# A change to a kernel

A Trainium2 kernel in Tile. Each change is traced through the code before it is run; then its result is given, and at the end why.

## The inputs

From the reference program:

~~~python
D_MODEL = 1024
BATCH = 1
SEQ = 1024
DEPTH = 2
N_MIXERS = 4
RMS_EPS = 1e-6
NEG = -1e30
D_FF = -(-(8 * D_MODEL) // (3 * 256)) * 256
HEAD_DIM = 64
ATT_HEADS = D_MODEL // HEAD_DIM
ROPE_DIM = HEAD_DIM // 4
ROPE_THETA = 500000.0
S5_GROUP = 16
S5_GROUPS = D_MODEL // S5_GROUP
S5_STATE = 64
S5_DT_MIN = 1e-3
S5_DT_MAX = 1e-1
DIL_PATTERNS = ((128, 1), (512, 4), (2048, 16))
DIL_BLOCK = 128
HGRN_HEAD_DIM = 128
HGRN_HEADS = D_MODEL // HGRN_HEAD_DIM
HGRN_CHUNK = 64
MOBA_BLOCK = 256
MOBA_TOPK = 3
MOBA_Q_CHUNK = 32
kernel_name = "hybrid_s5_dilated_hgrn2_moba_trunk"
~~~

The reference program's inputs, by name, type and shape:

~~~text
x: float32 [1, 1024, 1024]
positions: int32 [1, 1024]
norm_mix: float32 [2, 1024]
norm_ffn: float32 [2, 1024]
norm_final: float32 [1024]
s5_a_re: float32 [1, 64, 64]
s5_a_im: float32 [1, 64, 64]
s5_log_dt: float32 [1, 64]
s5_b_re: float32 [1, 64, 64, 16]
s5_b_im: float32 [1, 64, 64, 16]
s5_c_re: float32 [1, 64, 16, 64]
s5_c_im: float32 [1, 64, 16, 64]
s5_d: float32 [1, 1024]
s5_w_glu: float32 [1, 1024, 2048]
s5_b_glu: float32 [1, 2048]
dil_w_qkv: float32 [1, 1024, 3072]
dil_w_o: float32 [1, 1024, 1024]
hgrn_w_in: float32 [0, 1024, 4096]
hgrn_lower_bound: float32 [2, 1024]
hgrn_norm: float32 [0, 128]
hgrn_w_o: float32 [0, 1024, 1024]
moba_w_qkv: float32 [0, 1024, 3072]
moba_w_o: float32 [0, 1024, 1024]
ffn_w_gate_up: float32 [2, 1024, 5632]
ffn_w_down: float32 [2, 2816, 1024]
~~~

## The kernel

This version passes the check below. Parts that the changes do not touch are left out, as marked.

~~~python
import math
from contextlib import ExitStack
import numpy as np
import concourse.bass as bass
import concourse.tile as tile
from concourse import mybir
F32 = mybir.dt.float32
F32R = mybir.dt.float32r
I32 = mybir.dt.int32
AF = mybir.ActivationFunctionType
ALU = mybir.AluOpType
PSUM = bass.MemoryType.PSUM
DRAM = bass.MemoryType.DRAM
D = 1024
S = 1024
NT = 8
DFF = 2816
NF = DFF // 128
HEADS = 16
EPS = 1e-6
NEG = -1e30
MAGIC = 12582912.0
LOG2E = 1.4426950408889634
LN2_HI = 0.693359375
LN2_LO = -2.12194440e-4
TWO_PI_1 = 6.28125
TWO_PI_2 = float(np.float32(2 * math.pi - 6.28125))
TWO_PI_3 = 2 * math.pi - 6.28125 - TWO_PI_2
PI_SAFE = 3.1415925
ROPE_THETA = 500000.0
def shape_constants():
    ident = np.eye(128, dtype=np.float32)
    i16 = np.tile(np.eye(16, dtype=np.float32), (8, 1))
    p = np.arange(128)[:, None]
    u = np.arange(1024)[None, :]
    delta = p + 896 - u
    c = ((delta >= 0) & (delta <= 128)).astype(np.float64)
    c += (delta >= 0) & (delta % 4 == 0) & (delta <= 512)
    c += (delta >= 0) & (delta % 16 == 0) & (delta <= 2048)
    lc = np.where(c > 0, 8.0 * np.log(np.maximum(c, 1.0)), NEG).astype(np.float32)
# ... lines 41 to 46 stand in the diff
    top = ExitStack()
    const = top.enter_context(tc.tile_pool(name="const", bufs=1))
    wpool = top.enter_context(tc.tile_pool(name="wpool", bufs=3))
    zpool = top.enter_context(tc.tile_pool(name="zpool", bufs=16))
    cnt = [0]
    def uid(s):
        cnt[0] += 1
        return f"{s}_{cnt[0]}"
    cur = {}
    def B4(name, dt=F32, shape=(128, 1024)):
        return cur["big"].tile(list(shape), dt, tag="b4", name=uid(name))
    def Z4(name, dt=F32, shape=(128, 1024)):
        return zpool.tile(list(shape), dt, tag="z4", name=uid(name))
    def T2(name, dt=F32, shape=(128, 512)):
        return cur["t2"].tile(list(shape), dt, tag="t2", name=uid(name))
    def dump(name, ap):
        if dbg is not None and name in dbg:
            nc.sync.dma_start(dbg[name], ap)
    def copy(o, i):
        A.activation(o, i, AF.Copy)
    cst = const.tile([128, 152], F32, name="cst")
    nc.sync.dma_start(cst, a["cst"])
    ident, i16, inv = cst[:, 0:128], cst[:, 128:144], cst[:, 144:152]
    vec = const.tile([128, 56], F32, name="vec")
# ... lines 71 to 76 left out
    def load_w(src, g=None, view=(8, 128)):
        raw = wpool.tile([128, 1024], F32, tag="raw", name=uid("wraw"), bufs=2)
        hi = whl.tile([128, 1024], F32R, tag="whi", name=uid("whi"), bufs=3)
        lo = whl.tile([128, 1024], F32R, tag="wlo", name=uid("wlo"), bufs=3)
        for dst, s in src:
            nc.sync.dma_start(dst(raw), s)
        if g is not None:
            r3 = raw.rearrange("p (k c) -> p k c", k=view[0])
            G.tensor_tensor(r3, r3, g.unsqueeze(2).to_broadcast([128, view[0], view[1]]), op=ALU.mult)
        copy(hi, raw)
        V.tensor_sub(lo, raw, hi.bitcast(F32))
        return hi, lo
    def w_cols(w, c0):
        return [(lambda r: r.rearrange("p (k c) -> p k c", k=8),
                 w[:, c0:c0 + 128].rearrange("(k p) c -> p k c", p=128))]
    def w_rows(w, k):
        return [(lambda r: r, w[k * 128:(k + 1) * 128, :])]
    def mm3(ps, lh, ll, rh, rl, first, last):
        T.matmul(ps, lh, rh, start=first, stop=False)
        T.matmul(ps, lh, rl, start=False, stop=False)
        T.matmul(ps, ll, rh, start=False, stop=last)
    def sincos(pool, shape, theta, tag):
        n = pool.tile(shape, F32, name=tag + "_n")
        V.tensor_scalar(n, theta, 1.0 / (2 * math.pi), MAGIC, op0=ALU.mult, op1=ALU.add)
        V.tensor_scalar(n, n, MAGIC, None, op0=ALU.subtract)
        for cst in (TWO_PI_1, TWO_PI_2, TWO_PI_3):
            V.scalar_tensor_tensor(theta, n, -cst, theta, op0=ALU.mult, op1=ALU.add)
        V.tensor_scalar(theta, theta, PI_SAFE, -PI_SAFE, op0=ALU.min, op1=ALU.max)
        V.scalar_tensor_tensor(n, theta, -1.0, theta, op0=ALU.mult, op1=ALU.max)
        co = pool.tile(shape, F32, name=tag + "_c")
        si = pool.tile(shape, F32, name=tag + "_s")
        A.activation(si, theta, AF.Sin)
        A.activation(co, n, AF.Sin, bias=halfpi, scale=-1.0)
        return co, si
    def exp_acc(pool, shape, x, tag):
        n = pool.tile(shape, F32, name=tag + "_n")
        r = pool.tile(shape, F32, name=tag + "_r")
        q = pool.tile(shape, F32, name=tag + "_q")
        e = pool.tile(shape, I32, name=tag + "_e")
        V.tensor_scalar(r, x, -87.0, 88.0, op0=ALU.max, op1=ALU.min)
        V.tensor_scalar(n, r, LOG2E, MAGIC, op0=ALU.mult, op1=ALU.add)
        V.tensor_scalar(n, n, MAGIC, None, op0=ALU.subtract)
        V.scalar_tensor_tensor(r, n, -LN2_HI, r, op0=ALU.mult, op1=ALU.add)
        V.scalar_tensor_tensor(r, n, -LN2_LO, r, op0=ALU.mult, op1=ALU.add)
        V.tensor_scalar(e, n, 127.0, 8388608.0, op0=ALU.add, op1=ALU.mult)
        V.tensor_scalar(q, r, 1.0 / 5040, None, op0=ALU.mult)
# ... lines 123 to 125 left out
        V.scalar_tensor_tensor(o, q, 1.0, e.bitcast(F32), op0=ALU.add, op1=ALU.mult)
        return o
    s5 = ExitStack()
    cur["big"] = s5.enter_context(tc.tile_pool(name="big5", bufs=25))
    sm = s5.enter_context(tc.tile_pool(name="sm", bufs=1))
# ... lines 131 to 173 left out
    for tl in (rho, bbd, kbuf, sst):
# ... lines 175 to 183 left out
    bglu, g_mix1, g_ffn, dsk, g_mix0 = vec[:, 0:16], vec[:, 16:24], (vec[:, 24:32], vec[:, 32:40]), vec[:, 40:48], vec[:, 48:56]
# ... lines 185 to 192 left out
    V.tensor_scalar(n0, n0, MAGIC, None, op0=ALU.subtract)
# ... lines 194 to 229 left out
    pt = sm.tile([128, 2, 4, 32], F32, name="pt")
    for lo_, n in ((1, 1), (2, 2), (4, 4)):
        src = pw[:, :, 1:1 + n]
        mr = pw[:, 0, lo_:lo_ + 1].to_broadcast([128, n, 32])
        mi = pw[:, 1, lo_:lo_ + 1].to_broadcast([128, n, 32])
        dst = pw[:, :, lo_ + 1:lo_ + 1 + n]
# ... lines 236 to 250 left out
        A.activation(junk, X[j], AF.Square, accum_out=ss[:, j:j + 1])
    V.tensor_scalar(ss, ss, 1.0 / D, EPS, op0=ALU.mult, op1=ALU.add)
    G.tensor_tensor(rs0, ss, mhalf, op=ALU.pow)
    tabs = [[None, None], [None, None]]
    def st_tab(h):
# ... lines 256 to 258 left out
        qs = slice(16 * h, 16 * h + 16)
# ... lines 260 to 263 left out
        for k in range(1, 6):
# ... lines 265 to 267 left out
            t1, t2 = tt[:, 0, :, :n], tt[:, 1, :, :n]
# ... lines 269 to 276 left out
    def st_ct():
# ... lines 278 to 285 left out
        pv = PT("pv")
# ... lines 287 to 301 left out
        for hf in range(2):
# ... lines 303 to 313 left out
        for hf in range(2):
# ... lines 315 to 319 left out
    def st_p(t):
        qs = slice(4 * t, 4 * t + 4)
# ... lines 322 to 339 left out
    def st_g(t):
        qs = slice(4 * t, 4 * t + 4)
# ... lines 342 to 352 left out
    def st_k(t):
        qs = slice(4 * t, 4 * t + 4)
# ... lines 355 to 373 left out
    def st_e(t):
        qs = slice(4 * t, 4 * t + 4)
# ... lines 376 to 386 left out
    def st_rot(t):
# ... lines 388 to 391 left out
        def ev(ri):
            return E[:, ri].rearrange("p q (s m) -> p q s m", s=2)
# ... lines 394 to 402 left out
    def st_s(t):
        qs = slice(4 * t, 4 * t + 4)
# ... lines 405 to 431 left out
    def st_y(t):
        sd, U, T0, GG = sst[t % 2], Us.pop(t), Ts.pop(t), Gs.pop(t)
        Y = pey.tile([128, 2, 4, 128], F32, tag="ey", name=uid("Y"))
        for e in range(2):
            for q in range(4):
                T.matmul(Y[:, e, q], U[:, 2 * q + e], T0[:, 2 * q + e], start=(q == 0), stop=False)
            for q in range(4):
                for ri in range(2):
                    T.matmul(Y[:, e, q], sd[64 * e:64 * e + 64, ri, q, 0:128],
                             GG[64 * e:64 * e + 64, ri, q].rearrange("p d c -> p (d c)"),
                             start=False, stop=(ri == 1 and q == 3))
        Z = B4("Z", shape=(128, 8, 4, 2, 16))
        for e in range(2):
            A.activation(Z[:, :, :, e].rearrange("m i q c -> m q i c"),
                         Y[:, e].rearrange("m q (i c) -> m q i c", c=16), AF.Gelu_apprx_tanh)
        Zs[t] = Z
    def st_z(t):
        Z = Zs.pop(t)
        zh = Z4(f"zh{t}", F32R)
        ps = []
        for hf in range(2):
            p = PT("pZ")
            for ii in range(4):
                T.transpose(p[:, ii * 128:(ii + 1) * 128], Z[:, 4 * hf + ii].rearrange("m q e c -> m (q e c)"), ident)
            copy(zh[:, 512 * hf:512 * hf + 512], p)
            ps.append(p)
        ZH.append(zh)
        Zp[t] = ps
    def st_zl(t):
        zl = Z4(f"zl{t}", F32R)
        for hf, p in enumerate(Zp.pop(t)):
            cs = slice(512 * hf, 512 * hf + 512)
            V.tensor_sub(zl[:, cs], p, ZH[t][:, cs].bitcast(F32))
        ZL.append(zl)
        dump(f"z{t}", ZH[t].bitcast(F32))
        dump(f"zl{t}", zl.bitcast(F32))
# ... lines 468 to 471 left out
    ms = tc.manual_schedule()
# ... lines 473 to 478 left out
    for t in range(NT + 2):
        if t < NT:
            st_rot(t)
        if t + 1 < NT:
            st_pt(t + 1)
        if t + 2 < NT:
            st_p(t + 2)
        if t < NT:
            st_k(t)
        if t + 1 < NT:
            st_e(t + 1)
        if t > 1:
            st_zl(t - 2)
        if t + 2 < NT:
            st_u(t + 2)
        if 0 < t <= NT:
            st_y(t - 1)
        if t < NT:
            st_s(t)
            st_t0(t)
        if 0 < t <= NT:
            st_z(t - 1)
        if t + 1 < NT:
            st_g(t + 1)
        if t == 2:
            st_tab(1)
        if t < 4:
            st_x(2 * t)
            st_x(2 * t + 1)
    ms.__exit__(None, None, None)
# ... lines 509 to 515 stand in the diff
    pm = ff.enter_context(tc.tile_pool(name="pm", bufs=8, space=PSUM))
    def PB(name):
        return pm.tile([128, 512], F32, tag="b", name=uid(name))
    def half(ap, hf):
        return ap[:, 512 * hf:512 * hf + 512]
    HH, HL = [], []
    acc = B4("acc0")
    accv = acc.rearrange("p (m i) -> p i m", i=8)
    for m in range(NT):
        ps = [[PB("glu") for _ in range(2)] for _ in range(2)]
        for vg in range(2):
            w = load_w(w_cols(a["s5_w_glu"][0], 1024 * vg + 128 * m))
            for hf in range(2):
                for k in range(NT):
                    ks = slice(128 * k, 128 * k + 128)
                    mm3(ps[hf][vg], w[0][:, ks], w[1][:, ks], half(ZH[k], hf), half(ZL[k], hf), k == 0, k == NT - 1)
        hh = B4(f"hh{m}", F32R)
        hl = hlp.tile([128, 1024], F32R, tag="hl", name=uid("hl"))
        xt = B4("xtl")
        nc.sync.dma_start(xt, xts[m])
        for hf in range(2):
            sg = T2("sg")
            A.activation(sg, ps[hf][1], AF.Sigmoid, bias=bglu[:, 8 + m:9 + m])
            V.scalar_tensor_tensor(sg, ps[hf][0], bglu[:, m:m + 1], sg, op0=ALU.add, op1=ALU.mult)
            V.tensor_add(sg, sg, half(xt, hf))
            sg3 = sg.rearrange("p (i m) -> p i m", i=4)
            hs = slice(4 * hf, 4 * hf + 4)
            hv = hh.rearrange("p (m i) -> p i m", i=8)[:, hs]
            lv = hl.rearrange("p (m i) -> p i m", i=8)[:, hs]
            copy(hv, sg3)
            V.tensor_sub(lv, sg3, hv.bitcast(F32))
            if m == 0:
                A.activation(accv[:, hs], sg3, AF.Square)
            else:
                A.activation(sg, sg, AF.Square)
                G.tensor_add(accv[:, hs], accv[:, hs], sg3)
        HH.append(hh)
        HL.append(hl)
        dump(f"h0_{m}", hh.bitcast(F32))
    def rstd_compact(acc, nm):
        p = PB("st")
        for b in range(8):
            T.matmul(p[:, b:b + 1], acc[:, 128 * b:128 * b + 128], ones_c, start=True, stop=True)
        ms = rpool.tile([128, 8], F32, name=nm + "_ms")
        V.tensor_scalar(ms, p[:, 0:8], EPS, None, op0=ALU.add)
        r = rpool.tile([128, 8], F32, name=nm + "_r")
        G.tensor_tensor(r, ms, mhalf, op=ALU.pow)
        return r
    def rstd_bcast(acc, nm):
        r = rstd_compact(acc, nm)
        rb = B4(nm + "rb")
        for hf in range(2):
            p = PB("rb")
            for b in range(4):
                c = 4 * hf + b
                T.matmul(p[:, 128 * b:128 * b + 128], r[:, c:c + 1].to_broadcast([128, 128]), ident, start=True, stop=True)
            copy(half(rb, hf), p)
        return rb
    def gate_up(layer, acc):
# ... lines 575 to 578 left out
        for m in range(NF):
            ps = [[PB("gu") for _ in range(2)] for _ in range(2)]
            for vg in range(2):
                ww = load_w(w_cols(w, DFF * vg + 128 * m), g)
                for hf in range(2):
                    for k in range(NT):
                        ks = slice(128 * k, 128 * k + 128)
                        mm3(ps[hf][vg], ww[0][:, ks], ww[1][:, ks], half(HH[k], hf), half(HL[k], hf), k == 0, k == NT - 1)
            if rb is None:
                rb = rstd_bcast(acc, f"ffn{layer}")
            hd = Z4(f"hid{layer}_{m}") if m < 16 else B4(f"hid{layer}_{m}")
            for hf in range(2):
                s_ = T2("s_")
                V.tensor_mul(s_, ps[hf][0], half(rb, hf))
                V.tensor_mul(half(hd, hf), ps[hf][1], half(rb, hf))
                A.activation(s_, s_, AF.Silu)
                G.tensor_mul(half(hd, hf), half(hd, hf), s_)
            hid.append(hd)
        return hid
    def split_half(src, hf):
        h_, l_ = T2("sh", F32R), T2("sl", F32R)
        copy(h_, half(src, hf))
        V.tensor_sub(l_, half(src, hf), h_.bitcast(F32))
        return h_, l_
    def down_feature(src, w, acc, tag):
        nk = len(src)
        for hf in range(2):
            ps = [PB("dn") for _ in range(8)]
            for k0 in range(0, nk, 2):
                ws_ = [load_w(w_rows(w, k)) for k in (k0, k0 + 1)]
                ss_ = [split_half(src[k], hf) for k in (k0, k0 + 1)]
                for m in range(NT):
                    for i in range(2):
                        k = k0 + i
                        mm3(ps[m], ws_[i][0][:, 128 * m:128 * m + 128], ws_[i][1][:, 128 * m:128 * m + 128],
                            ss_[i][0], ss_[i][1], k == 0, k == nk - 1)
            for m in range(NT):
                tmp = T2("dtmp")
                V.tensor_add(tmp, ps[m], half(HH[m], hf).bitcast(F32))
                V.tensor_add(tmp, tmp, half(HL[m], hf).bitcast(F32))
                copy(half(HH[m], hf), tmp)
                V.tensor_sub(half(HL[m], hf), tmp, half(HH[m], hf).bitcast(F32))
                if m == 0:
                    A.activation(half(acc, hf), tmp, AF.Square)
                else:
                    A.activation(tmp, tmp, AF.Square)
                    G.tensor_add(half(acc, hf), half(acc, hf), tmp)
                if hf == 1:
                    dump(f"{tag}_{m}", HH[m].bitcast(F32))
    hid = gate_up(0, acc)
    acc = B4("acc1")
    down_feature(hid, a["ffn_w_down"][0], acc, "h1")
    rs1 = rstd_compact(acc, "mix1")
# ... lines 632 to 641 stand in the diff
    nc.sync.dma_start(posi, a["positions"][0].rearrange("(t p) -> p t", p=128))
    posf = am.tile([128, 8], F32, name="posf")
    V.tensor_copy(posf, posi)
    th = am.tile([128, 8, 8], F32, name="th")
    V.tensor_mul(th, posf.unsqueeze(2).to_broadcast([128, 8, 8]), inv.unsqueeze(1).to_broadcast([128, 8, 8]))
    rc, rsn = sincos(am, [128, 8, 8], th, "rope")
    wqkv = a["dil_w_qkv"][0]
    O = [None] * 8
    def w_qk(p, kq):
        ks = slice(512 * kq, 512 * kq + 512)
        r = []
        for x in range(2):
            c0 = 1024 * x + 128 * p
            r.append((lambda rw, x=x: rw.rearrange("p (k x c) -> p k x c", k=4, x=2)[:, :, x],
                      wqkv[ks, c0:c0 + 128].rearrange("(k p) c -> p k c", p=128)))
        return r
    def w_v(p, kq):
        ks = slice(512 * kq, 512 * kq + 512)
        c0 = 2048 + 128 * p
        return [(lambda rw: rw.rearrange("p (k c) -> p k c", k=4),
# ... lines 662 to 811 stand in the diff
    identr = const.tile([128, 128], F32R, name="identr")
    copy(identr, ident)
    wd = a["ffn_w_down"][1]
    for hf in range(2):
        ps = [[PB("fin") for _ in range(2)] for _ in range(4)]
        for k0 in range(0, NF, 2):
            ws_ = [load_w(w_rows(wd, k)) for k in (k0, k0 + 1)]
            ss_ = [split_half(hid[k], hf) for k in (k0, k0 + 1)]
            for tt in range(4):
                ts_ = slice(128 * tt, 128 * tt + 128)
                for ch in range(2):
                    for i in range(2):
                        mm3(ps[tt][ch], ss_[i][0][:, ts_], ss_[i][1][:, ts_], half(ws_[i][0], ch), half(ws_[i][1], ch),
                            k0 + i == 0, False)
        for tt in range(4):
            t0 = 512 * hf + 128 * tt
            for k in range(NT):
                for hx in (HH, HL):
                    T.matmul(ps[tt][k // 4][:, 128 * (k % 4):128 * (k % 4) + 128], hx[k][:, t0:t0 + 128], identr,
                             start=False, stop=(hx is HL and k % 4 == 3))
            fs = rpool.tile([128, 4], F32, tag="fs", name=uid("fs"), bufs=2)
            for ch in range(2):
                jk = T2("jk")
                A.activation(jk, ps[tt][ch], AF.Square, accum_out=fs[:, ch:ch + 1])
            V.tensor_add(fs[:, 2:3], fs[:, 0:1], fs[:, 1:2])
            V.tensor_scalar(fs[:, 2:3], fs[:, 2:3], 1.0 / D, EPS, op0=ALU.mult, op1=ALU.add)
            G.tensor_tensor(fs[:, 3:4], fs[:, 2:3], mhalf[:, 0:1], op=ALU.pow)
            ot = B4("ot")
            for ch in range(2):
                V.scalar_tensor_tensor(half(ot, ch), ps[tt][ch], fs[:, 3:4], half(gf, ch), op0=ALU.mult, op1=ALU.mult)
            nc.sync.dma_start(out[0, t0:t0 + 128, :], ot)
    ff.close()
    top.close()
_INS = ["x", "positions", "norm_mix", "norm_ffn", "norm_final", "s5_a_re", "s5_a_im", "s5_log_dt", "s5_b_re",
        "s5_b_im", "s5_c_re", "s5_c_im", "s5_d", "s5_w_glu", "s5_b_glu", "dil_w_qkv", "dil_w_o", "ffn_w_gate_up",
        "ffn_w_down"]
def kernel(**inputs):
# ... lines 849 to 854 left out
    for name, arr in data.items():
        arrays[f"in_{name}_dram"] = arr
        aps[name] = nc.dram_tensor(f"in_{name}_dram", arr.shape, mybir.dt.from_np(arr.dtype), kind="ExternalInput").ap()
# ... lines 858 to 862 left out
~~~

## The check

Each version is built for the chip and then run in the instruction-level simulator with its race detector on. The run must end, and the outputs must be finite and agree with the reference within bounds. A version can fail by a data race, a semaphore race, a deadlock, NaN or inf, wrong values, a read of memory that it has not written, or a refusal by the build. The simulator fills memory that was never written with NaN and refuses most reads of bytes that still belong to an earlier tile. Tile gives a tile its slot at its first write; tiles of one tag take their slots in the order in which the code first writes them, while other ready work may be reordered; a deadlock over slots is found when the kernel is built.

## Change 1, to the kernel above

~~~diff
--- before.py
+++ after.py
@@ -41,6 +41,67 @@
     inv = (np.float32(ROPE_THETA) ** (-np.arange(0, 16, 2, dtype=np.float32) / np.float32(16))).astype(np.float32)
     inv = np.broadcast_to(inv[None, :], (128, 8))
     return {"cst": np.ascontiguousarray(np.concatenate([ident, i16, inv], axis=1)), "lc": lc}
+class Steps:
+    LAT = {"pe": 0.12, "act": 0.12, "dve": 0.1, "pool": 0.15, "sp": 3.0}
+    def __init__(self, slots):
+        self.free = dict(slots)
+        self.ops = []
+        self.chains = {}
+    def op(self, eng, cost, at, fn, deps=(), take=(), give=(), chain=None):
+        o = dict(eng=eng, cost=cost, at=at, fn=fn, n=len(deps), outs=[], take=list(take), give=list(give), ready=0.0,
+                 i=len(self.ops), chain=chain)
+        if chain:
+            self.chains.setdefault(chain, []).append(o)
+        for d in deps:
+            d["outs"].append(o)
+        self.ops.append(o)
+        return o
+    def run(self):
+        busy = {e: 0.0 for e in self.LAT}
+        waiting = {e: [o for o in self.ops if o["eng"] == e and o["n"] == 0] for e in busy}
+        gives = []
+        t, left = 0.0, len(self.ops)
+        while left:
+            for g in [g for g in gives if g[0] <= t]:
+                gives.remove(g)
+                for r in g[1]:
+                    self.free[r] += 1
+            moved = False
+            for e in busy:
+                if busy[e] > t:
+                    continue
+                best = None
+                for o in waiting[e]:
+                    if o["chain"] and self.chains[o["chain"]][0] is not o:
+                        continue
+                    if o["ready"] <= t and all(self.free[r] >= o["take"].count(r) for r in o["take"]):
+                        if best is None or (o["at"], o["i"]) < (best["at"], best["i"]):
+                            best = o
+                if best is None:
+                    continue
+                moved = True
+                left -= 1
+                waiting[e].remove(best)
+                if best["chain"]:
+                    self.chains[best["chain"]].pop(0)
+                for r in best["take"]:
+                    self.free[r] -= 1
+                best["fn"]()
+                busy[e] = t + best["cost"]
+                end = busy[e] + self.LAT[e]
+                if best["give"]:
+                    gives.append((end, best["give"]))
+                for d in best["outs"]:
+                    d["n"] -= 1
+                    d["ready"] = max(d["ready"], end)
+                    if d["n"] == 0:
+                        waiting[d["eng"]].append(d)
+            if not moved:
+                nxt = [b for b in busy.values() if b > t] + [g[0] for g in gives] + \
+                      [o["ready"] for w in waiting.values() for o in w if o["ready"] > t]
+                assert nxt, [(o["eng"], o["at"], o["take"]) for w in waiting.values() for o in w]
+                t = min(nxt)
+        self.end = t
 def trunk(tc, a, out, dbg=None):
     nc = tc.nc
     V, A, G, T = nc.vector, nc.scalar, nc.gpsimd, nc.tensor
@@ -509,7 +570,7 @@
     s5.close()
     whl = top.enter_context(tc.tile_pool(name="whl", bufs=3))
     cur["big"] = top.enter_context(tc.tile_pool(name="big", bufs=16))
-    cur["t2"] = top.enter_context(tc.tile_pool(name="t2p", bufs=5))
+    cur["t2"] = top.enter_context(tc.tile_pool(name="t2p", bufs=6))
     hlp = top.enter_context(tc.tile_pool(name="hlp", bufs=8))
     rpool = top.enter_context(tc.tile_pool(name="rpool", bufs=1))
     ff = ExitStack()
@@ -632,10 +693,10 @@
     ff.close()
     at = ExitStack()
     am = at.enter_context(tc.tile_pool(name="am", bufs=1))
-    pqk = at.enter_context(tc.tile_pool(name="pqk", bufs=1, space=PSUM))
+    pqk = at.enter_context(tc.tile_pool(name="pqk", bufs=2, space=PSUM))
     psc = at.enter_context(tc.tile_pool(name="psc", bufs=2, space=PSUM))
     ptp = at.enter_context(tc.tile_pool(name="ptp", bufs=2, space=PSUM))
-    pov = at.enter_context(tc.tile_pool(name="pov", bufs=1, space=PSUM))
+    pov = at.enter_context(tc.tile_pool(name="pov", bufs=2, space=PSUM))
     lc = B4("lc")
     nc.sync.dma_start(lc, a["lc"])
     posi = am.tile([128, 8], I32, name="posi")
@@ -662,150 +723,301 @@
                  wqkv[ks, c0:c0 + 256].rearrange("(k p) c -> p k c", p=128))]
     vt = {}
     qkst = {}
-    def proj256(ws_, tau):
-        p = pqk.tile([128, 512], F32, tag="qk", name=uid("pqk"))
+    sch = Steps({"z": 16, "s": 5, "nat": 2, "t2": 4, "tx": 2, "raw": 2, "w": 3, "sc": 2, "pt": 2, "po": 2, "qk": 2, "mx": 6})
+    op = sch.op
+    ACT_, DVE_, POOL_, PE_, SP_ = "act", "dve", "pool", "pe", "sp"
+    def c_act(n, psum=1, ap=0):
+        return 0.093 + 0.00083 * n + 0.051 * psum + 0.093 * ap
+    def c_dve(n):
+        return 0.065 + 0.00104 * n
+    def weights(at_, parts):
+        src, g = parts
+        t = {}
+        def dma():
+            t["raw"] = wpool.tile([128, 1024], F32, tag="raw", name=uid("wraw"), bufs=2)
+            for dst, s in src:
+                nc.sync.dma_start(dst(t["raw"]), s)
+        def scale():
+            r3 = t["raw"].rearrange("p (k c) -> p k c", k=4)
+            G.tensor_tensor(r3, r3, g.unsqueeze(2).to_broadcast([128, 4, 256]), op=ALU.mult)
+        def hi():
+            t["hi"] = whl.tile([128, 1024], F32R, tag="whi", name=uid("whi"), bufs=3)
+            copy(t["hi"], t["raw"])
+        def lo():
+            t["lo"] = whl.tile([128, 1024], F32R, tag="wlo", name=uid("wlo"), bufs=3)
+            V.tensor_sub(t["lo"], t["raw"], t["hi"].bitcast(F32))
+        o = op(SP_, 0.5 * len(src), at_ - 14, dma, take=["raw"])
+        o = op(POOL_, 1.85, at_ - 8, scale, [o])
+        o = op(ACT_, c_act(1024, 0), at_ - 3, hi, [o], take=["w"])
+        o = op(DVE_, c_dve(1024), at_ - 2, lo, [o], give=["raw"])
+        return t, o
+    def project(ws_, tau, at_, span, first, deps, give, prefix):
+        t = {}
         ts_ = slice(128 * tau, 128 * tau + 128)
-        for k in range(NT):
-            w = ws_[k // 4]
-            cs = slice(256 * (k % 4), 256 * (k % 4) + 256)
-            mm3(p[:, 0:256], HH[k][:, ts_], HL[k][:, ts_], w[0][:, cs], w[1][:, cs], k == 0, k == NT - 1)
-        return p
-    def stage_v(p):
-        ws_ = [load_w(w_v(p, kq), g_mix1[:, 4 * kq:4 * kq + 4], (4, 256)) for kq in range(2)]
-        tl = [Z4(f"v{p}_{i}", F32R, (128, 8, 2, 64)) for i in range(4)]
+        last = None
+        for c in range(4):
+            def mm(c=c):
+                if c == 0:
+                    t["p"] = pqk.tile([128, 256], F32, tag="qk", name=uid("pqk"))
+                for k in (2 * c, 2 * c + 1):
+                    w = ws_[k // 4][0]
+                    cs = slice(256 * (k % 4), 256 * (k % 4) + 256)
+                    mm3(t["p"][:, 0:256], HH[k][:, ts_], HL[k][:, ts_], w["hi"][:, cs], w["lo"][:, cs], k == 0, k == NT - 1)
+            d = [ws_[c // 2][1]] + ([last] if last else [])
+            g_ = give if c % 2 == 1 else []
+            last = op(PE_, 0.66, at_ + span * c / 4, mm, d, take=["qk"] if c == 0 else [], give=g_, chain="qk")
+        return t, last
+    def v_group(p, a0, a1):
+        ws_ = [weights(a0, (w_v(p, kq), g_mix1[:, 4 * kq:4 * kq + 4])) for kq in range(2)]
+        tl = [{} for _ in range(4)]
+        span = (a1 - a0) / 8
+        ends = []
         for tau in range(8):
-            ps = proj256(ws_, tau)
+            at_ = a0 + span * tau
+            t, l = project(ws_, tau, at_, span, tau == 0, [], ["w"] if tau == 7 else [], f"v{p}")
+            prev = None
             for i in range(4):
-                src = ps[:, 64 * i:64 * i + 64]
-                A.activation(tl[i][:, tau, 0], src, AF.Copy, scale=rs1[:, tau:tau + 1])
-                V.scalar_tensor_tensor(tl[i][:, tau, 1], src, rs1[:, tau:tau + 1], tl[i][:, tau, 0].bitcast(F32),
-                                       op0=ALU.mult, op1=ALU.subtract)
+                def hi(i=i, tau=tau, t=t):
+                    if tau == 0:
+                        tl[i]["v"] = Z4(f"v{p}_{i}", F32R, (128, 8, 2, 64))
+                    A.activation(tl[i]["v"][:, tau, 0], t["p"][:, 64 * i:64 * i + 64], AF.Copy, scale=rs1[:, tau:tau + 1])
+                def lo(i=i, tau=tau, t=t):
+                    V.scalar_tensor_tensor(tl[i]["v"][:, tau, 1], t["p"][:, 64 * i:64 * i + 64], rs1[:, tau:tau + 1],
+                                           tl[i]["v"][:, tau, 0].bitcast(F32), op0=ALU.mult, op1=ALU.subtract)
+                h_ = op(ACT_, 0.2, at_ + span, hi, [l], take=["z"] if tau == 0 else [])
+                prev = op(DVE_, 0.2, at_ + span, lo, [h_] + ([prev] if prev else []), give=["qk"] if i == 3 else [])
+            ends.append(prev)
         for i in range(4):
-            vt[2 * p + i] = tl[i]
-    def stage_qk(p):
-        ws_ = [load_w(w_qk(p, kq), g_mix1[:, 4 * kq:4 * kq + 4], (4, 256)) for kq in range(2)]
-        nat = [B4(f"nat{p}{i}", shape=(128, 4, 4, 64)) for i in range(2)]
-        for tau in range(8):
-            ps = proj256(ws_, tau)
-            A.activation(nat[tau // 4][:, tau % 4].rearrange("t h d -> t (h d)"), ps[:, 0:256], AF.Copy,
-                         scale=rs1[:, tau:tau + 1])
+            vt[2 * p + i] = (tl[i], ends)
+    def qk_pair(p, a0, a1):
+        ws_ = [weights(a0, (w_qk(p, kq), g_mix1[:, 4 * kq:4 * kq + 4])) for kq in range(2)]
+        span = (a1 - a0) / 8
+        nat = [{}, {}]
+        t_ = {}
+        done = {}
         for hf in range(2):
-            tl = nat[hf]
-            rp = T2("rp", shape=(128, 4, 4, 4, 8))
-            cb = rc[:, 4 * hf:4 * hf + 4].unsqueeze(2).to_broadcast([128, 4, 4, 8])
-            sb = rsn[:, 4 * hf:4 * hf + 4].unsqueeze(2).to_broadcast([128, 4, 4, 8])
-            x1, x2 = tl[:, :, :, 0:8], tl[:, :, :, 8:16]
-            G.tensor_mul(rp[:, 0], x1, cb)
-            G.tensor_mul(rp[:, 1], x2, sb)
-            G.tensor_mul(rp[:, 2], x2, cb)
-            G.tensor_mul(rp[:, 3], x1, sb)
-            G.tensor_sub(x1, rp[:, 0], rp[:, 1])
-            G.tensor_add(x2, rp[:, 2], rp[:, 3])
-        Q = [B4(f"Q{p}{h}", F32R) for h in range(2)]
-        KH = [B4(f"KH{p}{h}", F32R) for h in range(2)]
-        KL = Z4(f"KL{p}", F32R)
-        for hf in range(2):
+            evs = []
+            for tau in range(4 * hf, 4 * hf + 4):
+                at_ = a0 + span * tau
+                t, l = project(ws_, tau, at_, span, tau == 0, [], ["w"] if tau == 7 else [], f"q{p}")
+                def ev(t=t, tau=tau, hf=hf):
+                    if tau % 4 == 0:
+                        nat[hf]["n"] = B4(f"nat{p}{hf}", shape=(128, 4, 4, 64))
+                    A.activation(nat[hf]["n"][:, tau % 4].rearrange("t h d -> t (h d)"), t["p"][:, 0:256], AF.Copy,
+                                 scale=rs1[:, tau:tau + 1])
+                evs.append(op(ACT_, c_act(256, 1, 1), at_ + span, ev, [l], take=["nat"] if tau % 4 == 0 else [], give=["qk"]))
+            at_ = a0 + span * 4 * (hf + 1)
+            r = op(POOL_, 1.9, at_ - 2, lambda hf=hf: rope(nat[hf]["n"], hf), evs, take=["tx"], give=["tx"])
             cs = slice(512 * hf, 512 * hf + 512)
             for x in range(2):
-                pt_ = ptp.tile([128, 512], F32, tag="pt", name=uid("ptqk"))
+                h = {}
+                def tr(x=x, hf=hf, h=h):
+                    h["p"] = ptp.tile([128, 512], F32, tag="pt", name=uid("ptqk"))
+                    for b in range(4):
+                        T.transpose(h["p"][:, 128 * b:128 * b + 128],
+                                    nat[hf]["n"][:, b, 2 * x:2 * x + 2].rearrange("t h d -> t (h d)"), ident)
+                def evq(x=x, hf=hf, h=h, cs=cs, i=0):
+                    own, oth = slice(64 * i, 64 * i + 64), slice(64 - 64 * i, 128 - 64 * i)
+                    if x == 0:
+                        if hf == 0:
+                            t_["Q", i] = Z4(f"Q{p}{i}", F32R)
+                        copy(t_["Q", i][own, cs], h["p"][own])
+                    else:
+                        if hf == 0:
+                            t_["KH", i] = Z4(f"KH{p}{i}", F32R)
+                        copy(t_["KH", i][own, cs], h["p"][own])
+                        copy(t_["KH", i][oth, cs], h["p"][own])
+                def evl(x=x, hf=hf, h=h, cs=cs, i=0):
+                    own, oth = slice(64 * i, 64 * i + 64), slice(64 - 64 * i, 128 - 64 * i)
+                    if x == 0:
+                        V.tensor_sub(t_["Q", i][oth, cs], h["p"][own], t_["Q", i][own, cs].bitcast(F32))
+                    else:
+                        if hf == 0 and i == 0:
+                            t_["KL"] = Z4(f"KL{p}", F32R)
+                        V.tensor_sub(t_["KL"][own, cs], h["p"][own], t_["KH", i][own, cs].bitcast(F32))
+                o1 = op(PE_, 0.44, at_, tr, [r], take=["pt"] + (["z"] * (2 + x) if hf == 0 else []), give=["nat"] if x == 1 else [])
+                prev = None
+                for i in range(2):
+                    o2 = op(ACT_, c_act(512) * (1 + x), at_ + 0.1, lambda f=evq, i=i: f(i=i), [o1])
+                    prev = op(DVE_, c_dve(512), at_ + 0.1, lambda f=evl, i=i: f(i=i), [o2] + ([prev] if prev else []),
+                              give=["pt"] if i == 1 else [])
+                    done[hf, x, i] = [o2, prev]
+        qkst[p] = (t_, done)
+    def unit(p, h, gq, a_s, a_t, a_e, last_of_head, pair):
+        qk, done = qkst[p]
+        own = slice(64 * h, 64 * h + 64)
+        vv, vends = vt[2 * p + h]
+        qdeps = [o for hf in range(1 + gq // 2) for x in range(2) for o in done[hf, x, h]]
+        blk = [{}, {}]
+        exps = []
+        for b in range(2):
+            i = 2 * gq + b
+            n = 128 * (i + 1)
+            t = blk[b]
+            def sc(t=t, n=n, i=i):
+                t["sc"] = psc.tile([128, 1024], F32, tag="sc", name=uid("sc"))
+                qs = slice(128 * i, 128 * i + 128)
+                for c0 in range(0, n, 512):
+                    w = min(512, n - c0)
+                    T.matmul(t["sc"][:, c0:c0 + w], qk["Q", h][:, qs], qk["KH", h][:, c0:c0 + w], start=True, stop=False)
+                    T.matmul(t["sc"][:, c0:c0 + w], qk["Q", h][own, qs], qk["KL"][own, c0:c0 + w], start=False, stop=True)
+            def mask(t=t, n=n, i=i):
+                t["s"] = B4("s_")
+                t["mx"] = am.tile([128, 2], F32, tag="mx", name=uid("mx"), bufs=6)
+                V.tensor_tensor_reduce(t["s"][:, 0:n], t["sc"][:, 0:n], lc[:, 896 - 128 * i:1024], op0=ALU.add, op1=ALU.max,
+                                       scale=1.0, scalar=-3.0e38, accum_out=t["mx"][:, 0:1])
+                V.tensor_scalar(t["mx"][:, 1:2], t["mx"][:, 0:1], -0.125, None, op0=ALU.mult)
+            def ex(t=t, n=n, i=i):
+                if "den" not in pair:
+                    pair["den"] = am.tile([128, 2, 8], F32, tag="den", name=uid("den"), bufs=2)
+                A.activation(t["s"][:, 0:n], t["s"][:, 0:n], AF.Exp, bias=t["mx"][:, 1:2], scale=0.125,
+                             accum_out=pair["den"][:, h, i:i + 1])
+            give = []
+            if last_of_head and b == 1:
+                give = ["z"] * (2 if h == 0 else 3)
+            o = op(PE_, 0.000422 * 2 * n + 0.02, a_s + 0.01 * b, sc, qdeps, take=["sc"], give=give, chain="sc")
+            o = op(DVE_, c_dve(n) + 0.13, a_s + 0.5, mask, [o], take=["s", "mx"], give=["sc"], chain="mask")
+            exps.append(op(ACT_, c_act(n, 0, 1) + 0.09, a_s + 1, ex, [o], give=["mx"]))
+            pair.setdefault("exps", []).append(exps[-1])
+        po = {}
+        pvl = None
+        for jp in range(gq + 1):
+            diag = jp == gq
+            t = {}
+            at_ = a_t + (a_e - a_t) * jp / (gq + 1)
+            def tr(t=t, jp=jp, diag=diag):
+                t["p"] = ptp.tile([128, 2, 2, 128], F32, tag="pt", name=uid("ptp"))
+                for jj in range(2):
+                    for ii in range(2):
+                        if diag and jj == 1 and ii == 0:
+                            continue
+                        j = 2 * jp + jj
+                        T.transpose(t["p"][:, jj, ii], blk[ii]["s"][:, 128 * j:128 * j + 128], ident)
+            rg = ((0, slice(0, 256)), (1, slice(128, 256))) if diag else ((slice(0, 2), slice(0, 256)),)
+            def hi(t=t, rg=rg, diag=diag):
+                t["ph"] = T2("ph", F32R, (128, 2, 256))
+                ptf = t["p"].rearrange("p a b c -> p a (b c)")
+                for jj, cs in rg:
+                    copy(t["ph"][:, jj, cs], ptf[:, jj, cs])
+                if diag and gq == 0:
+                    A.activation(t["ph"][:, 1, 0:128], ident, AF.Copy, scale=0.0)
+            def lo(t=t, rg=rg, diag=diag):
+                t["pl"] = T2("pl", F32R, (128, 2, 256))
+                ptf = t["p"].rearrange("p a b c -> p a (b c)")
+                for jj, cs in rg:
+                    V.tensor_sub(t["pl"][:, jj, cs], ptf[:, jj, cs], t["ph"][:, jj, cs].bitcast(F32))
+                if diag and gq == 0:
+                    V.tensor_sub(t["pl"][:, 1, 0:128], ident, ident)
+            def pv(t=t, jp=jp, diag=diag):
+                if jp == 0:
+                    po["p"] = pov.tile([128, 256], F32, tag="po", name=uid("po"))
+                v, pp_ = vv["v"], po["p"]
+                for jj in ((1, 0) if diag and gq > 0 else (0, 1)):
+                    j = 2 * jp + jj
+                    cs = slice(128, 256) if diag and jj == 1 and gq > 0 else slice(0, 256)
+                    fin = diag and jj == (0 if gq > 0 else 1)
+                    mms = [(pp_[0:64, cs], v[:, j, 0], t["pl"][:, jj, cs]),
+                           (pp_[:, cs], v[:, j].rearrange("k a d -> k (a d)"), t["ph"][:, jj, cs])]
+                    if j == 0:
+                        mms.reverse()
+                    for x, (o_, l_, r_) in enumerate(mms):
+                        T.matmul(o_, l_, r_, start=(j == 0 and x == 0), stop=(fin and x == 1))
+            give = []
+            if diag:
+                give = ["s", "s"]
+            o1 = op(PE_, 0.109 * (3 if diag else 4), at_, tr, exps, take=["pt"], give=give, chain="tr")
+            o2 = op(ACT_, c_act(512) + (0.15 if diag else 0) + (0.2 if diag and gq == 0 else 0), at_ + 0.1, hi, [o1], take=["t2", "t2"], chain="hi")
+            o3 = op(DVE_, c_dve(512) + (0.15 if diag and gq == 0 else 0), at_ + 0.2, lo, [o2], give=["pt"])
+            give = ["t2", "t2"]
+            if last_of_head and diag:
+                give = give + ["z"]
+            pvl = op(PE_, 0.44, at_ + 0.3, pv, [o3] + ([pvl] if pvl else []) + [e for e in vends[:2 * jp + 2]],
+                     take=["po"] if jp == 0 else [], give=give, chain="pv")
+        ol = {}
+        def cl():
+            if "o" not in pair:
+                pair["o"] = Z4(f"o{p}")
+            ol["t"] = T2("ol")[0:64, 0:256]
+            copy(ol["t"], po["p"][64:128])
+        def add():
+            V.tensor_add(pair["o"][own, 256 * gq:256 * gq + 256], po["p"][0:64], ol["t"])
+        tk = ["tx"] if "opened" in pair else ["tx", "z"]
+        pair["opened"] = True
+        o = op(ACT_, c_act(256), a_e, cl, [pvl], take=tk)
+        pair.setdefault("adds", []).append(op(DVE_, c_dve(256), a_e, add, [o], give=["po", "tx"]))
+    def finish(p, at_, pair):
+        t = {}
+        def rec():
+            t["rd"] = am.tile([128, 2, 8], F32, tag="rd", name=uid("rd"), bufs=2)
+            V.reciprocal(t["rd"], pair["den"])
+        r = op(DVE_, 0.12, at_, rec, pair["exps"])
+        last = []
+        for hf in range(2):
+            def wide(hf=hf):
+                t["w", hf] = T2("rdw", shape=(128, 4, 2, 64))
+                V.tensor_copy(t["w", hf], t["rd"][:, :, 4 * hf:4 * hf + 4].rearrange("q h b -> q b h").unsqueeze(3)
+                              .to_broadcast([128, 4, 2, 64]))
+            def bc(hf=hf):
+                t["p", hf] = ptp.tile([128, 512], F32, tag="pt", name=uid("prd"))
                 for b in range(4):
-                    T.transpose(pt_[:, 128 * b:128 * b + 128],
-                                nat[hf][:, b, 2 * x:2 * x + 2].rearrange("t h d -> t (h d)"), ident)
-                for h in range(2):
-                    own = slice(64 * h, 64 * h + 64)
-                    oth = slice(64 - 64 * h, 128 - 64 * h)
-                    if x == 0:
-                        copy(Q[h][own, cs], pt_[own])
-                        V.tensor_sub(Q[h][oth, cs], pt_[own], Q[h][own, cs].bitcast(F32))
-                    else:
-                        copy(KH[h][own, cs], pt_[own])
-                        copy(KH[h][oth, cs], pt_[own])
-                if x == 1:
-                    for h in range(2):
-                        own = slice(64 * h, 64 * h + 64)
-                        V.tensor_sub(KL[own, cs], pt_[own], KH[h][own, cs].bitcast(F32))
-        qkst[p] = (Q, KH, KL)
-    def stage_attn(p):
-        Q, KH, KL = qkst.pop(p)
-        o = Z4(f"o{p}")
-        O[p] = o
-        for h in range(2):
-            own = slice(64 * h, 64 * h + 64)
-            v = vt.pop(2 * p + h)
-            den = am.tile([128, 8], F32, tag="den", name=uid("den"), bufs=2)
-            pos = [None] * 8
-            for gq in range(4):
-                for i in (2 * gq, 2 * gq + 1):
-                    n = 128 * (i + 1)
-                    qs = slice(128 * i, 128 * i + 128)
-                    sc = psc.tile([128, 1024], F32, tag="sc", name=uid("sc"))
-                    for c0 in range(0, n, 512):
-                        w = min(512, n - c0)
-                        T.matmul(sc[:, c0:c0 + w], Q[h][:, qs], KH[h][:, c0:c0 + w], start=True, stop=False)
-                        T.matmul(sc[:, c0:c0 + w], Q[h][own, qs], KL[own, c0:c0 + w], start=False, stop=True)
-                    s_ = B4("s_")
-                    mx = am.tile([128, 2], F32, tag="mx", name=uid("mx"), bufs=4)
-                    V.tensor_tensor_reduce(s_[:, 0:n], sc[:, 0:n], lc[:, 896 - 128 * i:1024], op0=ALU.add, op1=ALU.max,
-                                           scale=1.0, scalar=-3.0e38, accum_out=mx[:, 0:1])
-                    V.tensor_scalar(mx[:, 1:2], mx[:, 0:1], -0.125, None, op0=ALU.mult)
-                    A.activation(s_[:, 0:n], s_[:, 0:n], AF.Exp, bias=mx[:, 1:2], scale=0.125, accum_out=den[:, i:i + 1])
-                    pos[i] = s_
-                po = pov.tile([128, 256], F32, tag="po", name=uid("po"))
-                nj = 2 * gq + 2
-                for jp in range(gq + 1):
-                    pt_ = ptp.tile([128, 2, 2, 128], F32, tag="pt", name=uid("ptp"))
-                    diag = jp == gq
-                    for jj in range(2):
-                        for ii in range(2):
-                            if diag and jj == 1 and ii == 0:
-                                continue
-                            j = 2 * jp + jj
-                            T.transpose(pt_[:, jj, ii], pos[2 * gq + ii][:, 128 * j:128 * j + 128], ident)
-                    ph, pl = T2("ph", F32R, (128, 2, 256)), T2("pl", F32R, (128, 2, 256))
-                    ptf = pt_.rearrange("p a b c -> p a (b c)")
-                    if diag:
-                        rg = [(0, slice(0, 256)), (1, slice(128, 256))]
-                        for jj, cs in rg:
-                            copy(ph[:, jj, cs], ptf[:, jj, cs])
-                            V.tensor_sub(pl[:, jj, cs], ptf[:, jj, cs], ph[:, jj, cs].bitcast(F32))
-                    else:
-                        copy(ph, ptf)
-                        V.tensor_sub(pl, ptf, ph.bitcast(F32))
-                    if diag and gq == 0:
-                        for t_ in (ph, pl):
-                            A.activation(t_[:, 1, 0:128], ident, AF.Copy, scale=0.0)
-                    for jj in ((1, 0) if diag and gq > 0 else (0, 1)):
-                        j = 2 * jp + jj
-                        cs = slice(128, 256) if diag and jj == 1 and gq > 0 else slice(0, 256)
-                        fin = diag and jj == (0 if gq > 0 else 1)
-                        mms = [(po[0:64, cs], v[:, j, 0], pl[:, jj, cs]),
-                               (po[:, cs], v[:, j].rearrange("k a d -> k (a d)"), ph[:, jj, cs])]
-                        if j == 0:
-                            mms.reverse()
-                        for x, (o_, l_, r_) in enumerate(mms):
-                            T.matmul(o_, l_, r_, start=(j == 0 and x == 0), stop=(fin and x == 1))
-                rd = am.tile([128, 2], F32, tag="rd", name=uid("rd"), bufs=2)
-                V.reciprocal(rd, den[:, 2 * gq:2 * gq + 2])
-                pr = ptp.tile([128, 512], F32, tag="pt", name=uid("prd"))
-                for ii in range(2):
-                    T.matmul(pr[:, 128 * ii:128 * ii + 128], rd[:, ii:ii + 1].to_broadcast([128, 128]), ident, start=True, stop=True)
-                rdb = am.tile([64, 256], F32, tag="rdb", name=uid("rdb"), bufs=1)
-                copy(rdb, pr[0:64, 0:256])
-                ol = am.tile([64, 256], F32, tag="ol", name=uid("ol"), bufs=1)
-                copy(ol, po[64:128])
-                V.tensor_add(ol, po[0:64], ol)
-                V.tensor_mul(o[own, 256 * gq:256 * gq + 256], ol, rdb)
+                    T.matmul(t["p", hf][:, 128 * b:128 * b + 128],
+                             t["w", hf][:, b].rearrange("q h d -> q (h d)"), ident, start=True, stop=True)
+            def mul(hf=hf):
+                V.tensor_mul(half(pair["o"], hf), half(pair["o"], hf), t["p", hf])
+            o = op(DVE_, 0.6, at_, wide, [r] + pair["adds"], take=["tx"])
+            o = op(PE_, 0.87, at_, bc, [o] + last, take=["pt"], give=["tx"])
+            last = [op(DVE_, c_dve(512), at_ + 0.1, mul, [o] + last, give=["pt"])]
+        def put():
+            nc.sync.dma_start(os_[p], pair["o"])
+            dump(f"o{p}", pair["o"])
+        op(SP_, 0.5, at_, put, last, give=["z"])
+    def rope(tl, hf):
+        rp = T2("rp", shape=(128, 4, 4, 4, 8))
+        cb = rc[:, 4 * hf:4 * hf + 4].unsqueeze(2).to_broadcast([128, 4, 4, 8])
+        sb = rsn[:, 4 * hf:4 * hf + 4].unsqueeze(2).to_broadcast([128, 4, 4, 8])
+        x1, x2 = tl[:, :, :, 0:8], tl[:, :, :, 8:16]
+        G.tensor_mul(rp[:, 0], x1, cb)
+        G.tensor_mul(rp[:, 1], x2, sb)
+        G.tensor_mul(rp[:, 2], x2, cb)
+        G.tensor_mul(rp[:, 3], x1, sb)
+        G.tensor_sub(x1, rp[:, 0], rp[:, 1])
+        G.tensor_add(x2, rp[:, 2], rp[:, 3])
+    os_ = top.enter_context(tc.tile_pool(name="osp", bufs=1, space=DRAM)).tile([8, 128, 1024], F32, name="osp")
+    ORDER = (0, 1, 2, 3)
+    PL = 60.0
+    qk_pair(0, -42, -21)
+    v_group(0, -21, 0)
     for p in range(8):
-        if p % 2 == 0:
-            stage_v(p)
-        stage_qk(p)
-        stage_attn(p)
-        dump(f"o{p}", O[p])
+        b0 = PL * p
+        if p < 7:
+            if p % 2 == 0:
+                qk_pair(p + 1, b0 + 2, b0 + 50)
+            else:
+                qk_pair(p + 1, b0 - 2, b0 + 25)
+                v_group(p + 1, b0 + 27, b0 + 54)
+        pair = {}
+        starts, pos = [], 0.0
+        for s in range(8):
+            starts.append(b0 + PL * pos / 8)
+            pos += 1
+        starts.append(b0 + PL)
+        for s in range(8):
+            d = PL / 8
+            unit(p, s // 4, ORDER[s % 4], starts[s] - 1.5 * d, starts[s], starts[s + 1], s % 4 == 3, pair)
+        finish(p, b0 + PL + 2, pair)
+    with tc.manual_schedule():
+        sch.run()
+    if dbg is not None:
+        print('SCHED', sch.end)
     at.close()
     ff = ExitStack()
     pm = ff.enter_context(tc.tile_pool(name="pm2", bufs=8, space=PSUM))
     acc = B4("acc2")
-    down_feature(O, a["dil_w_o"][0], acc, "h2")
+    src = []
+    for p in range(8):
+        src.append(Z4("osrc"))
+        nc.sync.dma_start(src[p], os_[p])
+    down_feature(src, a["dil_w_o"][0], acc, "h2")
     hid = gate_up(1, acc)
     gf = B4("gf")
     nc.sync.dma_start(gf, a["norm_final"].unsqueeze(0).to_broadcast([128, 1024]))
~~~

### Trace

1. The hunks in order.
 - `Steps`: a host-side list scheduler with counted resources and chains.
 - `t2p`: `bufs` 5 to 6, one more 2 KiB slot per partition.
 - `pqk`: `bufs` 1 to 2. `pov`: `bufs` 1 to 2. `psc` and `ptp` stay at 2.
 - The attention body becomes ops: `weights`, `project`, `v_group`, `qk_pair`, `unit`, `finish`, `rope`. The tag `qk` shrinks from [128, 512] to [128, 256]. Q and KH move from `B4` to `Z4`. `rdb` and the `am` tile `ol` go. `den` and `rd` grow to [128, 2, 8], and `mx` goes to `bufs=6`.
 - A DRAM tile `osp` carries each `o`, and `Z4("osrc")` reads it back.

2. `Steps.run`. Each op is appended after its deps exist, since deps are returned ops. An op is called once when `n` is 0, and its dependents are lowered at that moment with `ready = end`, so each body runs after those it depends on. A `give` returns only at the simulated end plus latency. Can `best["fn"]()` reach a key before it is made? In `unit`, `t["s"]` is made in `mask`, read in `ex` (dep `o`), then in `tr` (deps `exps`). `po["p"]` is made at `jp == 0`, and later `pv` ops depend on `pvl`. This closes.

3. SBUF tags against the counters. `B4` has 16 slots: 8 `HH`, `lc`, and from the scheduler `"nat": 2` and `"s": 5`, which makes 16. `T2` has 6: `"t2": 4` plus `"tx": 2`. `raw` 2, `w` 3 and `mx` 6 match their `bufs`. `Z4` has 16 against `"z": 16`. One pair takes 2 (Q) at `x == 0` and 3 (KH twice, KL) at `x == 1`. It returns 2 at the last score of head 0 and 3 at that of head 1. Each `v` tile takes 1 and returns it at the head's last `pv`. `o` takes 1 and returns it in `put`. These balance.

4. Weights. `project` receives `["w"]` at `tau == 7` and gives it where `c % 2 == 1`, so c = 1 returns the first half-weight and c = 3 the second. At c = 1 the trip has used k = 0..3, all of `ws_[0]`; at c = 3 it has used k = 4..7. Two releases meet two takes. For k = 5, `cs` is 256 to 512 of `ws_[1]`, inside 1024.

5. Scores for trips. For gq = 0, b = 0: n = 128, `lc` slice 896:1024 is 128 wide. For gq = 1, b = 1: i = 3, n = 512, slice 512:1024. For gq = 3, b = 1: i = 7, n = 1024, slice 0:1024, two matmul pairs of 512 columns, one bank each. `qdeps` takes `range(1 + gq // 2)`: gq 0 and 1 need half 0 only (columns up to 512), gq 2 and 3 need both. The writers of `Q[own]`, `Q[oth]`, `KH` and `KL[own]` for head h are all in `done[hf, x, h]`. This closes.

6. P and V. The diagonal skips the transpose jj = 1, ii = 0, and for gq > 0 jj = 1 uses only columns 128:256 of `ph` and `pl`. For gq = 0 both full widths are read, and columns 0:128 are zeroed by an ACT copy with `scale=0.0` for `ph` and by `V.tensor_sub(..., ident, ident)` for `pl`. `ident` is finite, so that is zero. The first matmul on `po` is the 128-row one over all 256 columns with `start=True`, because `j == 0` reverses the list. It covers everything the later ones add to.

7. Normalisation. `wide` fills `rdw[q, b, h, d] = rd[q, h, 4*hf + b]`. The matmul against `ident` gives row `64*h + d`, column q, which is the layout of `o`. `rec` depends on all 16 exps of the pair, so all 2 x 8 columns of `den` are written. `mul` has one PSUM input and one SBUF input, legal for VectorE. `wide` depends on all `adds`.

8. DRAM return. `put` depends on the second `mul`, which itself follows the first through `last`. All eight rows `os_[p]` are written before the eight reads, and Tile orders the dependency. `down_feature` then reads eight `Z4` tiles, within the 16.

9. PSUM space, the pools of the attention phase. `ff.close()` comes first, so `pm` is gone. Open together in `at` are:
 - `pqk`: 2 slots of [128, 256] F32 = 1024 bytes.
 - `psc`: 2 slots of [128, 1024] F32 = 4096 bytes, two banks each.
 - `ptp`: 2 slots of 2048 bytes, one bank each.
 - `pov`: 2 slots of [128, 256] F32 = 1024 bytes.
 Raw bytes: 2048 + 8192 + 4096 + 2048 = 16384, exactly the 16 KiB per partition. Are raw bytes the measure? Tile pads every PSUM tile to whole banks of 2 KiB, and two live tiles never share a bank. Padded: 2 + 4 + 2 + 2 = 10 banks, 20480 bytes. The Trainium skill's page "PSUM — Partial Sum Buffer" gives 8 banks of 2 KiB per partition.

10. The same count on the earlier version: 1 + 4 + 2 + 1 = 8 banks, which just fits. Can the four pools avoid coexisting? All enter the one `at` stack, and none leaves before `at.close()`, after `sch.run()`. Every tag is used: `qk` in `project`, `sc` and `po` in `unit`, `pt` in three places. So the total is a real demand of 10 against 8. Shrinking `qk` from 512 to 256 columns saves nothing once a slot is padded to a bank.

11. If slots were packed by bytes instead, what would follow? Chain `"qk"` and chain `"pv"` keep accumulation groups whole, one after another, so a second group's `start=True` would not cut an open group in the shared bank. A PE write to one half beside an ACT or DVE read of the other half would then be a bank × quadrant collision unless ordered. That branch contradicts the bank padding and is only the remaining doubt.

12. Weighing. The scheduler, slot counters, masks, normalisation and DRAM round trip all close. The fault met first, on every schedule, is PSUM space: the second slots of `pqk` and `pov` take the phase from 8 to 10 banks. The forecast is a refusal by the build for lack of PSUM space. The uncertainty is whether 1 KiB slots of one tag are really padded separately.

Verdict before the run: the build refuses it (chance of passing: 35 in 100).

### Result

The version was refused by the build.

~~~text
ValueError: Not enough space for pool "pov" with 4 kb per partition, max_allocated=0 in MemoryType.PSUM. There was 0 banks left
  Pool allocated at kernel.py:699
  line 1072, in kernel: trunk(tc, aps, out)
  line 1056, in trunk: top.close()
~~~

## Trying a fix

Step 9 found this: `pov` asks for two padded banks, the message's 4 kb, while `pqk`, `psc` and `ptp` already hold eight, so 0 banks are left. A repair must free two banks and keep the counters `"po"` and `"qk"` equal to the pools' slots.

~~~diff
--- before.py
+++ after.py
@@ -694,8 +694,8 @@
     at = ExitStack()
     am = at.enter_context(tc.tile_pool(name="am", bufs=1))
-    pqk = at.enter_context(tc.tile_pool(name="pqk", bufs=2, space=PSUM))
+    pqk = at.enter_context(tc.tile_pool(name="pqk", bufs=1, space=PSUM))
     psc = at.enter_context(tc.tile_pool(name="psc", bufs=2, space=PSUM))
     ptp = at.enter_context(tc.tile_pool(name="ptp", bufs=2, space=PSUM))
-    pov = at.enter_context(tc.tile_pool(name="pov", bufs=2, space=PSUM))
+    pov = at.enter_context(tc.tile_pool(name="pov", bufs=1, space=PSUM))
     lc = B4("lc")
     nc.sync.dma_start(lc, a["lc"])
@@ -724,5 +724,5 @@
     vt = {}
     qkst = {}
-    sch = Steps({"z": 16, "s": 5, "nat": 2, "t2": 4, "tx": 2, "raw": 2, "w": 3, "sc": 2, "pt": 2, "po": 2, "qk": 2, "mx": 6})
+    sch = Steps({"z": 16, "s": 5, "nat": 2, "t2": 4, "tx": 2, "raw": 2, "w": 3, "sc": 2, "pt": 2, "po": 1, "qk": 1, "mx": 6})
     op = sch.op
     ACT_, DVE_, POOL_, PE_, SP_ = "act", "dve", "pool", "pe", "sp"
~~~

The pools now need 1 + 4 + 2 + 1 = 8 banks, and `Steps` issues a second `qk` or `po` tile only after the first is read. The new risk is a cycle among `po`, `t2`, `pt`, `tx` and `z`, which would trip `assert nxt`. If `o` waits for `z`, five `s` slots still let the scores of `gq` 3 finish and return two. SBUF is tight, though dropping `rdb` and `ol` offsets the sixth `T2` slot. A pass is likelier than not. Chance of passing: 72 in 100.

The patched version passed the check.

The pass confirms the 8-bank count and shows that neither the cycle the forecast feared nor an SBUF shortage arises; the patched version was not run on a chip. The patch cures the fault for the check, keeping the scheduler. It gives up the second `qk` and `po` slots, hence overlap between consecutive groups. Another place, untested, is `psc` at `bufs=1` with `"sc": 1`, also 8 banks.

## Why change 1 failed

The deciding rule is that Tile pads each PSUM tile to whole 2 KiB banks, and the Trainium skill's page "PSUM — Partial Sum Buffer" gives 8 banks of 2 KiB per partition. Before the change, single slots in `pqk` and `pov` kept the phase exactly at that limit. Either of the two raises alone would already have passed it, since no bank was spare.

On a chip. The build refuses this version, so no program exists and nothing reaches a chip.

The trace in hindsight. The trace's forecast was right. Steps 9 and 10 decided it and hold. The message also settles the doubt left in steps 11 and 12: 1 KiB slots are padded separately, so packing by bytes never arises. The traceback ends in `top.close()`, which comes after `sch.run()`, so the host scheduler of step 2 had already run to its end without its assertion. The refused build tested nothing of steps 3 to 8 on the device side. The pass of the patched version bears them out for its own schedule, with one slot each for `qk` and `po`.

To carry over. When a change raises `bufs` on PSUM pools that are open together, round every slot up to whole 2 KiB banks before summing against 8. Raw bytes can come to exactly 16 KiB and still not fit.
